# A change to a kernel

A Trainium2 kernel in raw Bass. Each change is traced through the code before it is run; then its result is given, and at the end why.

## The inputs

From the reference program:

~~~python
D_MODEL = 1024
BATCH = 1
SEQ = 256
DEPTH = 2
NUM_MIXERS = 4
RMS_EPS = 1e-6
ROPE_THETA = 500000.0
ATTN_BLOCK = 128
SSM_D_INNER = 2 * D_MODEL
SSM_HEAD_DIM = 64
SSM_N_HEADS = SSM_D_INNER // SSM_HEAD_DIM
SSM_D_STATE = 128
SSM_N_GROUPS = 8
SSM_CONV = 4
SSM_CHUNK = 128
SSM_BC_DIM = SSM_N_GROUPS * SSM_D_STATE
SSM_CONV_DIM = SSM_D_INNER + 2 * SSM_BC_DIM
SSM_IN_COLS = SSM_D_INNER + SSM_CONV_DIM + SSM_N_HEADS
SSM_DT_MIN = 0.001
SSM_DT_MAX = 0.1
MLA_N_HEADS = 16
MLA_Q_LORA = 3 * D_MODEL // 8
MLA_KV_LORA = D_MODEL // 4
MLA_NOPE_DIM = 128
MLA_ROPE_DIM = 64
MLA_V_DIM = 128
MLA_QK_DIM = MLA_NOPE_DIM + MLA_ROPE_DIM
MLA_WIDTH = MLA_N_HEADS * MLA_V_DIM
MLA_IN_COLS = MLA_Q_LORA + MLA_KV_LORA + MLA_ROPE_DIM + MLA_WIDTH
FOX_N_HEADS = 16
FOX_HEAD_DIM = 128
FOX_WIDTH = FOX_N_HEADS * FOX_HEAD_DIM
FOX_IN_COLS = 3 * FOX_WIDTH + FOX_N_HEADS + FOX_WIDTH
FOX_F_BIAS_MEAN = 3.0
DIL_CONFIGS = ((128, 1), (512, 4), (2048, 16))
DIL_N_HEADS = 8
DEPTH_2 = 1
def setup_inputs(seed=0):
    out = dict(first_inputs(seed))
    for name, value in second_inputs(seed + 1).items():
        if name != "x":
            out[name + "_2"] = value
    return out
def setup_inputs(seed=0):
    import zlib
    import numpy as np
    out = dict(_drawn_inputs(seed))
    spreads = {}
    factors = {'ssm_D': 5.974,
     'ssm_norm_w': 3.597,
     'mla_q_norm_w': 8.0,
     'mla_kv_norm_w': 8.0,
     'cmp_pos_k_2': 64.0,
     'cmp_pos_v_2': 23.49,
     'conv_b_2': 3.808,
     'conv_ln_g_2': 2.893,
     'conv_ln_b_2': 8.0,
     'b_conv_out_2': 4.987,
     'ffn_conv_b_2': 4.095,
     'g_ple_2': 21.632}
    for name, (base, spread) in spreads.items():
        noise = np.random.default_rng([zlib.crc32(name.encode()), seed]).standard_normal(out[name].shape)
        drawn = base * np.exp(spread * noise) if base else spread * noise
        out[name] = __import__('jax').numpy.asarray(drawn.astype(out[name].dtype))
    for name, factor in factors.items():
        out[name] = (out[name] * factor).astype(out[name].dtype)
    return out
~~~

## The kernel

This version passes the check below. Parts that the changes do not touch are left out, as marked.

~~~python
from contextlib import ExitStack
import numpy as np
import concourse.bass as bass
from concourse import mybir
P = 128
T = 256
TB = T // P
DM = 1024
KD = DM // P
EPS = 1e-6
SSM_DI, SSM_H, SSM_G, SSM_N = 2048, 32, 8, 128
SSM_PAIRS = SSM_DI // P
# ... lines 13 to 25 left out
KF = FF // P
# ... lines 27 to 43 left out
def weight_jobs():
    r = np.arange
    jobs = []
    def add(name, array, cols, consumer, kind="F", rows=None):
        jobs.append((name, array, np.asarray(cols), rows, kind, consumer))
# ... lines 49 to 123 left out
    for i in range(KF):
        add(f"fg{i}", "w_up_2", i * P + r(P), "dve")
        add(f"fv{i}", "w_up_2", FF + i * P + r(P), "dve")
    for n in range(KD):
        add(f"fd{n}", "w_down_2", n * P + r(P), "dve")
# ... lines 129 to 133 left out
    return jobs
def conv_tile(c):
    return c + SSM_PAIRS if c < 16 else c - 16
K_OF = {"ssm_in_w": 8, "ssm_out_w": 16, "mla_in_w": 8, "mla_uq_w": 3, "mla_ukv_w": 2, "mla_out_w": 16,
        "w_in_2": 8, "w_cmp_k1_2": 16, "w_cmp_v1_2": 16, "w_cmp_k2_2": 2, "w_cmp_v2_2": 2, "w_conv_out_2": 4,
        "w_o_nsa_2": 4, "w_out_2": 8, "w_up_2": 8, "w_down_2": KF, "w_ple_gate_2": 8, "w_ple_2": 2}
class Job:
    def __init__(self, name, kind, kt, wide, out, consumer, used):
        self.name, self.kind, self.kt, self.wide, self.out = name, kind, kt, wide, out
        self.consumer, self.used = consumer, used
        self.n_out = TB if kind == "V" else 1
        self.blocks = kt * wide
        self.at = [None] * kt
# ... lines 147 to 151 left out
SPLIT = {f"{name}0": [(f"{name}{n}", k0, k1) for k0, k1 in ((0, SO_EARLY), (SO_EARLY, 16)) for n in range(SO_FIRST)]
         for name in ("so", "mo")}
def plan():
    jobs, block, out = {}, 0, 0
# ... lines 156 to 158 left out
    for name, array, cols, _, kind, consumer in weight_jobs():
        kt, wide = K_OF[array], len(cols) // P
        j = jobs[name] = Job(name, kind, kt, wide, out, consumer, used[consumer])
# ... lines 162 to 167 left out
        elif not any(name == n for split in SPLIT.values() for n, _, _ in split):
            parts.append((name, 0, kt))
    last_use = {}
    for name, k0, k1 in parts:
        j = jobs[name]
        block += -block % j.wide
        for k in range(k0, k1):
# ... lines 175 to 178 left out
    for s, (name, k) in sorted(last_use.items()):
        j = jobs[name]
        if k == j.kt - 1:
# ... lines 182 to 185 left out
    return jobs, freed, done_with, releases, -(-block // BLK)
def output_banks(jobs):
    ring, bank, left_by = 0, [], []
    for j in jobs.values():
# ... lines 190 to 206 left out
CONST_COLS = {"ident": 0, "swap": 128, "mask_s": 256, "mask_t": 384, "cmp_add": 768, "cmp_ok": 896,
              "cos": 1024, "sin": 1280}
N_CONST = 1536
def build(nc, slabs_dram, vec_dram, const_dram, x_dram, p_dram, out_dram):
    f32, f32r, bf16, i32 = mybir.dt.float32, mybir.dt.float32r, mybir.dt.bfloat16, mybir.dt.int32
    ALU, ACT, AX = mybir.AluOpType, mybir.ActivationFunctionType, mybir.AxisListType
    jobs, freed, done_with, releases, n_slabs = plan()
    bank, left_by = output_banks(jobs)
    VC, n_vec = vector_columns()
    ctx = ExitStack()
    with ctx:
# ... lines 218 to 236 left out
        ident_b = sb("ident_b", [P, P], bf16)
        mask_s = sb("mask_s", [P, P], bf16)
        cmp_add = sb("cmp_add", [P, P], bf16)
        start_at(0)
        ones = sb("ones", [P, P])
        sqsum = sb("sqsum", [P, 2, T])
        late = sb("late", [P, T])
        ident = cst[:, 0:128]
# ... lines 245 to 265 left out
        uh, ul = ar("uh", [KD, T], f32r), ar("ul", [KD, T], f32r)
# ... lines 267 to 326 left out
        ffh, ffl = ar("ffh", [KF, T], f32r), ar("ffl", [KF, T], f32r)
# ... lines 328 to 365 left out
        def wait(eng, name, value):
            if value > 0:
                eng.wait_ge(sem(name), value)
        class Norm:
            count = squares = adds = scaled = parts = 0
            def __init__(self, src, kt, width, gain, ready, hi=None, lo=None, out=None, sqb=None, summed=False,
                         late=False, squared=True, groups=1, pool_low=False):
                self.src, self.kt, self.width, self.gain, self.ready = src, kt, width, gain, ready
                self.hi, self.lo, self.out, self.summed, self.late = hi, lo, out, summed, late
# ... lines 375 to 382 left out
                Norm.squares += kt if squared else 0
                Norm.adds += kt - 1 if summed and squared else 0
                Norm.scaled += 1 if late else kt
                Norm.parts += kt if hi else 0
        tile_of = lambda t: (lambda k: t[:, k, :])
        def evac(name):
            return lambda k: (f"{freed[jobs[f'{name}{k}'].out][0]}_evac", freed[jobs[f"{name}{k}"].out][1])
        sum_acc = PS_M
        into_u = dict(hi=tile_of(uh), lo=tile_of(ul), summed=True, late=True)
        n_ssm = Norm(tile_of(h), 8, DM, "norm0", lambda k: (f"x_in{k // LOAD_TILES}", 16), **into_u)
        n_grp = []
        for g in range(SSM_G - 1):
            last = g == SSM_G - 2
            n_grp.append(Norm((lambda k, g=g: gb[:, (2 * g + k) % 4, :]), 4 if last else 2, 256, ("ssm_nw", 2 * g),
                              (lambda k, g=g: ("gated", 2 * g + k + 1)),
                              (lambda k, g=g: ynh[:, 2 * g + k, :]), (lambda k, g=g: ynl[:, 2 * g + k, :]),
                              sqb=(lambda k, g=g: sq[:, (2 * g + k) % 8, :]), groups=2 if last else 1,
                              pool_low=True))
        n_mla = Norm(tile_of(h), 8, DM, "norm1", evac("so"), **into_u)
        n_kv = Norm(tile_of(ckr), 2, MLA_KV, "kvnorm", evac("ckv"), tile_of(ckh), tile_of(ckl),
                    sqb=lambda k: sq[:, 4 + k, :])
        n_q = Norm(tile_of(cqr), 3, MLA_Q, "qnorm", evac("cq"), tile_of(cqh), tile_of(cql))
        n_fin1 = Norm(tile_of(h), 8, DM, "final1", evac("mo"), out=tile_of(h), summed=True, squared=False)
        n_mix = Norm(tile_of(h), 8, DM, None, evac("mo"), sqb=lambda k: sq[:, 2 * (k % 4):2 * (k % 4) + 2, :], **into_u)
        n_mix.sum, n_mix.col, n_mix.root, n_fin1.root = sqsum[:, 1, :], TB, late_tok, root1
        n_fin1.t0, n_fin1.a0, n_mix.left, n_mix.read = n_mix.t0, n_mix.a0, n_fin1.left, n_fin1.read
        n_mix.d0, n_fin1.d0 = n_fin1.d0, n_fin1.d0 + 1
        n_mix.spread, n_fin1.spread = n_fin1.i, n_mix.i
        n_fin1.rstd = PS_TR[:, T:2 * T]
        n_ln = Norm(tile_of(ccv), CONV_CT, CONV_CT * P, "ln_g", lambda k: ("ln_centred", 1), out=lambda k: sq[:, k, :],
                    sqb=lambda k: sq[:, 4 + k, :])
        n_ffn = Norm(tile_of(h), 8, DM, "g_ffn", evac("wo"), **into_u)
        n_ple = Norm(tile_of(h), 8, DM, "g_ple", evac("fd"), **into_u)
        n_fin2 = Norm(tile_of(h), 8, DM, "g_final", lambda k: ("ple_added", k + 1), out=tile_of(outb), summed=True)
        def gain(n, k):
            if n is n_mix:
                return gain12[:, k:k + 1]
            name, at = n.gain if isinstance(n.gain, tuple) else (n.gain, 0)
            return v(name, at + k)
        def slab_cols(s):
            return BLK * DT_COLS if s == 0 else SLAB
        block = ctx.enter_context(nc.Block())
        @block.sync
        def _(sp_):
            for s in range(n_slabs):
                if s == 0:
                    sp_.dma_start(h[:, 0:LOAD_TILES, :], x_dram[:, 0:LOAD_TILES, :]).then_inc(sem("x_in0"), 16)
                    sp_.dma_start(vec[:, 0:FIRST_COLS], vec_dram[:, 0:FIRST_COLS]).then_inc(sem("gain_in"), 16)
                elif s == 1:
                    for i in range(LOAD_TILES, KD, LOAD_TILES):
                        sp_.dma_start(h[:, i:i + LOAD_TILES, :], x_dram[:, i:i + LOAD_TILES, :])\
                            .then_inc(sem(f"x_in{i // LOAD_TILES}"), 16)
                elif s == 4:
                    sp_.dma_start(cst[:], const_dram).then_inc(sem("const_in"), 16)
                    sp_.dma_start(vec[:, FIRST_COLS:], vec_dram[:, FIRST_COLS:]).then_inc(sem("vec_in"), 16)
                wait(sp_, "wl_ready", s - RAW_RING + 1)
                n = slab_cols(s)
                sp_.dma_start(raw[:, s % RAW_RING, 0:n], slabs_dram[s][:, 0:n]).then_inc(sem(f"slab_in{s % RAW_RING}"), 16)
                if s == jobs["fg8"].slab0:
                    wait(sp_, "dve_evac", freed[jobs["wo7"].out][1])
                    sp_.dma_start(pin[:], p_dram).then_inc(sem("p_in"), 16)
            for k in (0, 2, FINAL_DVE, 4):
                if k < FINAL_DVE:
                    sp_.wait_ge(sem("norm_scaled"), n_fin2.d0 + k + STORE_TILES)
                else:
                    sp_.wait_ge(sem("final_rest"), KD - FINAL_DVE)
                sp_.dma_start(out_dram[:, k:k + STORE_TILES, :], outb[:, k:k + STORE_TILES, :])\
                    .then_inc(sem("stored"), 16)
            sp_.wait_ge(sem("stored"), 16 * (KD // STORE_TILES))
        @block.gpsimd
        def _(pool):
            pool.wait_ge(sem("wl_ready"), FIRST_SLABS)
            for s in range(FIRST_SLABS, n_slabs):
                pool.wait_ge(sem("wh_ready"), s + 1)
                nc.gpsimd.tensor_tensor(wl[:, s % PART_RING, :], raw[:, s % RAW_RING, :],
                                        wh[:, s % PART_RING, :].bitcast(f32), ALU.subtract).then_inc(sem("wl_ready"), 1)
                for g, n in enumerate(n_grp[:-1]):
                    if s == jobs["sz0"].slab0 + 2 * g + 8:
                        pool.wait_ge(sem("norm_sq"), n.t0 + 2)
                        nc.gpsimd.tensor_tensor(n.sqb(0), n.sqb(0), n.sqb(1), ALU.add).then_inc(sem("sq_paired"), 1)
                for g, n in enumerate(n_grp):
                    if s == jobs["sz0"].slab0 + min(2 * g + 10, 2 * SSM_G + 5):
                        for k in range(n.kt):
                            pool.wait_ge(sem("norm_hi"), n.p0 + k + 1)
                            nc.gpsimd.tensor_tensor(n.lo(k), n.sqb(k), n.hi(k).bitcast(f32), ALU.subtract)\
                                .then_inc(sem("norm_lo"), 1)
            pool.wait_ge(sem("final_copy"), 1)
            for k in range(FINAL_DVE, KD):
                pool.wait_ge(sem("final_gain"), k - FINAL_DVE + 1)
                nc.gpsimd.tensor_tensor(outb[:, k, :], outb[:, k, :], late[:], ALU.mult).then_inc(sem("final_rest"), 1)
# ... lines 473 to 481 stand in the diff
                        who, n = freed[left_by[o]]
                        wait(pe, f"{who}_evac", n)
# ... lines 484 to 489 stand in the diff
                    b = j.at[k]
                    s = b // BLK
                    if s == 1 and b % BLK < BLK // 2:
                        pe.wait_ge(sem("wl_half"), 1)
                    elif s >= seen[0]:
                        pe.wait_ge(sem("wl_ready"), s + 1)
                        seen[0] = s + 1
                    c = (b % BLK) * width
                    w_h = wh[:, s % PART_RING, c:c + n_cols]
                    w_l = wl[:, s % PART_RING, c:c + n_cols]
                    for t, o in enumerate(outs):
                        first, last = k == 0, k == j.kt - 1
                        if j.kind == "F":
                            a_h, a_l = hi(k), lo(k)
                            res = o[0:width, 0:a_h.shape[-1]]
                            nc.tensor.matmul(res, w_h, a_h, start=first, stop=False)
                            nc.tensor.matmul(res, w_l, a_h, start=False, stop=False)
                            ins = nc.tensor.matmul(res, w_h, a_l, start=False, stop=last)
                        else:
                            rows = slice(t * P, (t + 1) * P)
                            a_h, a_l = hi(k)[:, rows], lo(k)[:, rows]
                            res = o[:, 0:n_cols]
                            nc.tensor.matmul(res, a_h, w_h, start=first, stop=False)
                            nc.tensor.matmul(res, a_h, w_l, start=False, stop=False)
                            ins = nc.tensor.matmul(res, a_l, w_h, start=False, stop=last)
                        if last:
                            ins.then_inc(sem("proj_done"), 1)
                    if (name, k) in releases:
                        ins.then_inc(sem("slab_done"), 1)
            def norm_sum(n):
                wait(pe, "norm_scaled", n.left)
                if n.summed:
                    pe.wait_ge(sem("sq_added"), n.a0 + n.kt - 1)
                per = n.kt // n.groups
                for c in range(n.groups * TB):
                    g, b = divmod(c, TB)
                    for k in range(1) if n.summed else range(g * per, (g + 1) * per):
                        if b == 0 and not n.summed:
                            wait(pe, "norm_sq", n.t0 + k + 1)
                        src = n.sum if n.summed else n.sqb(k)
                        ins = nc.tensor.matmul(PS_M[:, n.col + c:n.col + c + 1], src[:, b * P:(b + 1) * P], ones[:, 0:1],
                                               start=n.summed or k == g * per, stop=n.summed or k == (g + 1) * per - 1)
                ins.then_inc(sem("norm_sum"), 1)
            def group_sum(g):
                n = n_grp[g]
                wait(pe, "norm_scaled", n.left)
                pe.wait_ge(sem("sq_paired"), g + 1)
                for b in range(TB):
                    ins = nc.tensor.matmul(PS_M[:, n.col + b:n.col + b + 1], n.sqb(0)[:, b * P:(b + 1) * P], ones[:, 0:1],
                                           start=True, stop=True)
                ins.then_inc(sem("norm_sum"), 1)
            def norm_spread(n):
                pe.wait_ge(sem("norm_root"), n.i + 1)
                for b in range(n.groups * TB):
                    ins = nc.tensor.transpose(n.rstd[:, b * P:(b + 1) * P], n.root[:, b:b + 1].broadcast_to([P, P]), ident)
                ins.then_inc(sem("norm_spread"), 1)
            def norm(n):
                norm_sum(n)
                norm_spread(n)
            def parts_ready(n):
                return lambda k: wait(pe, "norm_lo", n.p0 + k + 1)
            def parts_then_sum(*norms):
                def ready(k):
                    wait(pe, "norm_lo", norms[-1].p0 + k + 1)
                    if k == KD - 1:
                        for n in norms:
                            norm_sum(n)
                return ready
            u = lambda k: uh[:, k, :]
            u_lo = lambda k: ul[:, k, :]
            pe.wait_ge(sem("memset"), 2)
            for _ in range(WARM_UP):
                nc.tensor.matmul(PS_TR[:, 0:P], ones[:], ones[:], start=True, stop=True)
            project("dt", u, u_lo, parts_ready(n_ssm))
            for c in range(SSM_CT):
                project(f"xbc{c}", u, u_lo)
                if c == 0:
                    norm_sum(n_ssm)
                elif c == 1:
                    pe.wait_ge(sem("const_in"), 16)
                    norm_spread(n_ssm)
                if c == 19:
                    pe.wait_ge(sem("dt_scan"), 8)
                    pe.wait_ge(sem("masks"), 1)
                    for i, src in enumerate((dtT, acr)):
                        for b in range(TB):
                            o = PS_TR[:, (2 * i + b) * SSM_H:(2 * i + b + 1) * SSM_H]
                            ins = nc.tensor.transpose(o, src[0:SSM_H, b * P:(b + 1) * P], ident[0:SSM_H, 0:SSM_H])
                    ins.then_inc(sem("dt_tr"), 1)
            def x_transpose(j):
# ... lines 580 to 583 left out
                for b in range(TB):
                    ins = nc.tensor.transpose(PS_TR[:, b * P:(b + 1) * P], xs[:, j, b * P:(b + 1) * P], ident)
                ins.then_inc(sem("x_tr"), 1)
            def decay_pair(hd):
                for e in range(2):
# ... lines 589 to 591 left out
                    for c in (0, 2):
                        nc.tensor.matmul(PS_S[e][:, c * P:(c + 1) * P], mask_s[:], ident_b[:], start=c == 0, stop=False,
# ... lines 594 to 618 left out
            project("sz0", u, u_lo)
            decay_pair(0)
            for j in range(SSM_PAIRS - 1):
                project(f"sz{j + 1}", u, u_lo)
# ... lines 623 to 633 left out
            def so_part(n, k0, k1, between=()):
                def ready(k):
# ... lines 636 to 639 left out
                project_part(f"so{n}", tile_of(ynh), tile_of(ynl), k0, k1, ready)
# ... lines 641 to 648 left out
            for n in range(SO_FIRST, KD):
                project(f"so{n}", tile_of(ynh), tile_of(ynl))
            for i, n in enumerate(["ckv0", "ckv1", "cq0", "cq1", "cq2", "kr"]):
                project(n, u, u_lo, parts_then_sum(n_mla) if i == 0 else None)
# ... lines 653 to 657 left out
            project("mz0", u, u_lo)
            norm_sum(n_q)
            project("mz1", u, u_lo)
            def rope_swap(i):
                if i:
                    pe.wait_ge(sem("rope_copied"), i)
                else:
                    pe.wait_ge(sem("dve_evac"), freed[jobs["kr"].out][1])
# ... lines 666 to 670 left out
            for n in range(4):
                if n == 1:
                    wait(pe, "gated", SSM_PAIRS)
                project(f"v{n}", tile_of(ckh), tile_of(ckl), parts_ready(n_kv) if n == 0 else None)
                if n == 0:
                    norm_spread(n_q)
            for i in range(8):
                project(f"qr{i}", tile_of(cqh), tile_of(cql), parts_ready(n_q) if i == 0 else None)
                if i:
                    rope_swap(i)
            def scores(p):
                wait(pe, "act_evac", freed[jobs[f"qn{2 * p + 1}"].out][1])
# ... lines 683 to 692 left out
                for e in range(2):
# ... lines 694 to 696 left out
                    for d in (0, 2):
                        ins = nc.tensor.matmul(PS_S[e][:, d * P:(d + 1) * P], ident_b[:], mask_s[:], start=False,
                                               stop=True, skip_group_check=True)
                    ins.then_inc(sem("score"), 1)
            def prob_transpose(hd):
# ... lines 702 to 705 left out
                for c in range(3):
                    ins = nc.tensor.transpose(PS_TR[:, c * P:(c + 1) * P], pn[:, hd % 2, c * P:(c + 1) * P], ident)
                ins.then_inc(sem("prob_tr"), 1)
            def values(hd):
# ... lines 710 to 713 left out
                elif hd == 1:
                    wait(pe, "norm_scaled", n_q.d0 + n_q.kt)
# ... lines 716 to 719 left out
            def head_proj(hd):
                project(f"kn{hd}", tile_of(ckh), tile_of(ckl))
                project(f"qn{hd}", tile_of(cqh), tile_of(cql))
# ... lines 723 to 726 left out
            for p in range(MLA_H // 2 - 1):
                for hd in (2 * p, 2 * p + 1):
                    head_proj(hd + 2)
                    project(f"mz{hd + 2}", u, u_lo)
# ... lines 731 to 734 left out
            def mo_part(n, k0, k1, between=()):
                def ready(k):
# ... lines 737 to 740 left out
                project_part(f"mo{n}", tile_of(ogh), tile_of(ogl), k0, k1, ready)
# ... lines 742 to 747 left out
            for n in range(SO_FIRST, KD):
                project(f"mo{n}", tile_of(ogh), tile_of(ogl))
            for i in range(CONV_CT):
                project(f"cg{i}", u, u_lo, parts_then_sum(n_fin1, n_mix) if i == 0 else None)
# ... lines 752 to 755 left out
                project(f"cv{i}", u, u_lo)
# ... lines 757 to 759 left out
            for n in ["kvc0", "kvc1", "nq0", "nq1", "nq2", "nq3", "ks", "kw", "vsw", "gates",
                      f"mg{GATES_BEFORE[0]}"]:
                project(n, u, u_lo)
            wait(pe, "norm_scaled", n_fin1.d0 + KD)
            wait(pe, "gates_sig", 1)
            for b in range(TB):
                ins = nc.tensor.transpose(PS_TR[:, b * P:(b + 1) * P], gT[:, b * P:(b + 1) * P], ident)
            ins.then_inc(sem("gates_tr"), 1)
            project("hk", tile_of(cxh), tile_of(cxl), lambda k: pe.wait_ge(sem("cmp_lo"), 1))
            for n in GATES_BEFORE[1:3]:
                project(f"mg{n}", u, u_lo)
            project("hv", tile_of(cxh), tile_of(cxl))
            project(f"mg{GATES_BEFORE[3]}", u, u_lo)
            pe.wait_ge(sem("act_evac"), freed[jobs["hv"].out][1])
            pe.wait_ge(sem("gates_read"), 1)
            for n in range(2):
                ins = nc.tensor.transpose(PS_TR[:, n * P:(n + 1) * P], hg[:, n * P:(n + 1) * P], ident)
            ins.then_inc(sem("cmp_hid_tr"), 1)
            project(f"mg{GATES_BEFORE[4]}", u, u_lo)
            for i, s in enumerate("kv"):
                project(f"c{s}", (lambda k, i=i: hgh[:, k, 64 * i:64 * i + 64]), (lambda k, i=i: hgl[:, k, 64 * i:64 * i + 64]),
                        lambda k: pe.wait_ge(sem("cmp_hid_lo"), 1))
            project(f"mg{GATES_BEFORE[5]}", u, u_lo)
            pe.wait_ge(sem("act_evac"), freed[jobs["cv"].out][1])
            nc.tensor.transpose(PS_TR[:, 0:P], vcT[:, :], ident).then_inc(sem("vc_tr"), 1)
            def conv_mean():
                pe.wait_ge(sem("conv_tap"), CONV_CT * (CONV_TAPS + 1))
                for k in range(CONV_CT):
                    ins = nc.tensor.matmul(conv_avg, ones[:], ccv[:, k, :], start=k == 0, stop=k == CONV_CT - 1)
                ins.then_inc(sem("ln_sum"), 1)
            def cmp_scores(j):
# ... lines 791 to 795 left out
                nc.tensor.matmul(cmp_logits, ident_b[:], cmp_add[:], start=False, stop=True,
                                 skip_group_check=True).then_inc(sem("cmp_score"), 1)
            def pair_scores(p):
                j, ty = divmod(p, 2)
                if p == 0:
                    for n in ("nq3", "ks", "kw"):
                        wait(pe, "dve_evac", freed[jobs[n].out][1])
                    wait(pe, "masks", 2)
                    wait(pe, "prob_norm", MLA_H)
                wait(pe, "nprob_norm", 2 * p)
                key = (ksT, kwT)[ty]
                for b in range(TB):
                    cols = slice(0, P) if b == 0 else slice(P, 3 * P)
                    for g in range(NSA_G):
                        r_ = slice(64 * g, 64 * g + 64)
                        nc.tensor.matmul(PS_S[g][:, cols], nq[r_, j, b * P:(b + 1) * P], key[r_, 0:(b + 1) * P],
                                         start=b == 0, stop=False, skip_group_check=True)
                for g in range(NSA_G):
                    for d in (0, 2):
                        ins = nc.tensor.matmul(PS_S[g][:, d * P:(d + 1) * P], ident_b[:], mask_n[:], start=False,
                                               stop=True, skip_group_check=True)
                    ins.then_inc(sem("nscore"), 1)
            def unit_transpose(x):
                wait(pe, "nprob_norm", x + 1)
                wait(pe, "nprob_tr_read", x)
                if x == 0:
                    wait(pe, "vc_read", 1)
                for c in range(3):
                    ins = nc.tensor.transpose(PS_TR[:, c * P:(c + 1) * P], npn[:, x % 4, c * P:(c + 1) * P], ident)
                ins.then_inc(sem("nprob_tr"), 1)
            def pair_accumulate(p):
                j, ty = divmod(p, 2)
                wait(pe, "nprob_tr_read", 2 * p + 2)
                if ty == 0:
                    wait(pe, "natt_lo", j)
                    pe.wait_ge(sem("ln_centred"), 1)
                for b in range(TB):
                    for g in range(NSA_G):
                        vcol = slice(ty * P + 64 * g, ty * P + 64 * g + 64)
                        ins = nc.tensor.matmul(PS_Y[64 * g:64 * g + 64, b * P:T], vsw[:, b, vcol],
                                               npT[:, g, b * T:T + b * P], start=ty == 0 and b == 0, stop=False,
                                               skip_group_check=True)
                ins.then_inc(sem("nvalue"), 1)
            def cmp_transpose(j):
                wait(pe, "cmp_prob", j + 1)
                nc.tensor.transpose(cmp_turned, cpn[:, :], ident).then_inc(sem("cmp_tr"), 1)
            def cmp_values(j):
                wait(pe, "cmp_tr_read", j + 1)
                for b in range(TB):
                    ins = nc.tensor.matmul(PS_Y[:, b * P:(b + 1) * P], vc[:, b, :], cpT[:], start=False, stop=b == 1,
                                           skip_group_check=True)
                ins.then_inc(sem("natt"), 1)
            cmp_scores(0)
            pair_scores(0)
            project(f"mg{GATES_BEFORE[6]}", u, u_lo)
            project(f"mg{GATES_BEFORE[7]}", u, u_lo)
            cmp_transpose(0)
            conv_mean()
            pair_scores(1)
            def sum_at_four(k):
                if k == 4:
                    pe.wait_ge(sem("cmp_tr_read"), 1)
                    norm_sum(n_ln)
            for x in range(NSA_UNITS):
                j, p = x // 4, x // 2
                unit_transpose(x)
                if x in CONV_BETWEEN:
                    project(f"yb{CONV_BETWEEN[x]}", tile_of(cnh), tile_of(cnl),
                            (lambda k: wait(pe, "conv_lo", k + 1)) if CONV_BETWEEN[x] == 0 else None)
                if x in GATES_BETWEEN:
                    project(f"mg{GATES_BETWEEN[x]}", u, u_lo, sum_at_four if x == 0 else None)
                if x == 1:
                    norm_spread(n_ln)
                elif x % 4 == 2 and j:
                    cmp_transpose(j)
                if x % 2:
                    pair_accumulate(p)
                    if p + 2 < NSA_UNITS // 2:
                        pair_scores(p + 2)
                if x % 4 == 3:
                    cmp_values(j)
                if x % 4 == 3 and j + 1 < NSA_J:
                    if j == 0:
                        pe.wait_ge(sem("conv_silu"), CONV_CT)
                    cmp_scores(j + 1)
            for n in range(KD):
# ... lines 882 to 894 stand in the diff
                if n == 1:
                    norm_spread(n_ple)
                if n:
                    project(f"pw{n - 1}", tile_of(ph), tile_of(pl), (lambda k: wait(pe, "p_lo", 1)) if n == 1 else None)
            pe.wait_ge(sem("sq_added"), n_fin2.a0 + KD - 2)
            wait(pe, "norm_sq", n_fin2.t0 + KD)
            for b in range(TB):
                c = slice(b * P, (b + 1) * P)
                nc.tensor.matmul(PS_M[:, b:b + 1], n_fin2.sum[:, c], ones[:, 0:1], start=True, stop=False)
                ins = nc.tensor.matmul(PS_M[:, b:b + 1], n_fin2.sqb(KD - 1)[:, c], ones[:, 0:1], start=False, stop=True)
            ins.then_inc(sem("norm_sum"), 1)
            norm_spread(n_fin2)
            for b in range(TB):
                ins = nc.tensor.transpose(PS_TR[:, b * P:(b + 1) * P], root[:, b:b + 1].broadcast_to([P, P]), ident)
            ins.then_inc(sem("final_spread"), 1)
        @block.scalar
        def _(act):
            split = [0]
            chain = [0]
            def link(ins):
                chain[0] += 1
                ins.then_inc(sem("act_chain"), 1)
                act.wait_ge(sem("act_chain"), chain[0])
            def feed(name):
                feed_slabs(min(jobs[name].slab0 + PART_RING - 1, n_slabs - 1))
            def feed_slabs(last):
                while split[0] <= last:
                    s = split[0]
                    act.wait_ge(sem(f"slab_in{s % RAW_RING}"), 16 * (s // RAW_RING + 1))
                    if s >= PART_RING:
                        act.wait_ge(sem(done_with[s - PART_RING][0]), done_with[s - PART_RING][1])
                    n = slab_cols(s)
                    nc.scalar.activation(wh[:, s % PART_RING, 0:n], raw[:, s % RAW_RING, 0:n], ACT.Copy)\
                        .then_inc(sem("wh_ready"), 1)
                    split[0] += 1
            def output(name, t=0):
                feed(name)
                o = jobs[name].out + t
                act.wait_ge(sem("proj_done"), o + 1)
                return psum[bank[o]]
            def square(n, k):
                wait(act, *n.ready(k))
                nc.scalar.activation(n.sqb(k), n.src(k), ACT.Square).then_inc(sem("norm_sq"), 1)
            def squares(n):
                for k in range(n.kt):
                    square(n, k)
            def high(n, k):
                wait(act, *n.ready(k))
                nc.scalar.activation(n.hi(k), n.src(k), ACT.Copy, scale=gain(n, k)).then_inc(sem("norm_hi"), 1)
            def square_and_high(n, k):
                wait(act, *n.ready(k))
                if n is n_mix:
                    if k >= 4:
                        act.wait_ge(sem("sq_added"), n.a0 + max(1, k - 4))
                    pair = n.sqb(k) if k else sum_acc[:].rearrange("p (a t) -> p a t", a=2)
                    nc.scalar.activation(pair[:, 0, :], n.src(k), ACT.Square)
                    nc.scalar.activation(pair[:, 1, :], n.src(k), ACT.Square, scale=gain(n_fin1, k))\
                        .then_inc(sem("norm_sq"), 1)
                else:
                    nc.scalar.activation(n.sqb(k), n.src(k), ACT.Square).then_inc(sem("norm_sq"), 1)
                high(n, k)
            def feed_and_square(prefix, n):
                for k in range(KD):
                    feed(f"{prefix}{k}")
                    if k:
                        square_and_high(n, k - 1)
                square_and_high(n, KD - 1)
            def high_parts(n):
                for k in range(n.kt):
                    act.wait_ge(sem("norm_scaled"), n.d0 + k + 1)
                    nc.scalar.activation(n.hi(k), n.sqb(k), ACT.Copy).then_inc(sem("norm_hi"), 1)
            def first_halves():
                act.wait_ge(sem("slab_in1"), 16)
                nc.scalar.activation(wh[:, 1, 0:SLAB // 2], raw[:, 1, 0:SLAB // 2], ACT.Copy).then_inc(sem("wh_half"), 1)
                nc.scalar.activation(wh[:, 1, SLAB // 2:], raw[:, 1, SLAB // 2:], ACT.Copy).then_inc(sem("wh_ready"), 1)
                split[0] += 1
            act.wait_ge(sem("memset"), 2)
            link(nc.scalar.activation(sq[:, KD - 1, 0:1], ones[:, 0:1], ACT.Copy))
            act.wait_ge(sem("gain_in"), 16)
            high(n_ssm, 0)
# ... lines 975 to 989 left out
            nc.scalar.activation(ident_b[:], ident, ACT.Copy)
            nc.scalar.activation(mask_s[:], cst[:, 256:384], ACT.Copy)
# ... lines 992 to 996 left out
            act.wait_ge(sem("dve_evac"), freed[jobs["dt"].out][1])
# ... lines 998 to 1037 left out
            for j in range(SSM_PAIRS):
# ... lines 1039 to 1043 left out
                wait(act, "dve_evac", freed[jobs[f"sz{j - 2}"].out][1] if j >= 2 else 0)
                nc.scalar.activation(zb[:, j % 2, :], psum[bank[jobs[f"sz{j}"].out]][:, 0:T], ACT.Tanh, scale=0.5)\
# ... lines 1046 to 1096 left out
            for p in range(MLA_H // 2):
# ... lines 1098 to 1102 left out
                for hd in (2 * p, 2 * p + 1):
# ... lines 1104 to 1108 left out
                    act.wait_ge(sem("dve_evac"), freed[jobs[f"mz{hd}"].out][1])
# ... lines 1110 to 1115 left out
            def scaled_output(name):
                feed(name)
                act.wait_ge(sem("dve_evac"), freed[jobs[name].out][1])
# ... lines 1119 to 1181 left out
            def conv_tanh(k0):
                wait(act, "conv_silu", k0)
                for k in (k0, k0 + 1):
# ... lines 1185 to 1253 left out
            feed_and_square("wo", n_ffn)
# ... lines 1255 to 1259 left out
            def ff_high(i):
                act.wait_ge(sem("ff_gated"), i + 1)
                nc.scalar.activation(ffh[:, i, :], ff_gated(i), ACT.Copy).then_inc(sem("ff_hi"), 1)
# ... lines 1263 to 1272 left out
            feed_and_square("fd", n_ple)
# ... lines 1274 to 1286 left out
        def _(dve):
# ... lines 1288 to 1292 left out
            def output(name, t=0):
                o = jobs[name].out + t
# ... lines 1295 to 1297 left out
            def scaled(n, k):
                dst = n.out(k) if n.out else n.sqb(k)
                r_ = n.rstd if n.groups == 1 else n.rstd[:, k * n.groups // n.kt * T:][:, 0:T]
                stt(dst, n.src(k), gain(n, k), r_, ALU.mult, ALU.mult).then_inc(sem("norm_scaled"), 1)
            def low_part(n, k):
                dve.wait_ge(sem("norm_hi"), n.p0 + k + 1)
                tt(n.lo(k), n.sqb(k), n.hi(k).bitcast(f32), ALU.subtract).then_inc(sem("norm_lo"), 1)
# ... lines 1305 to 1343 left out
                tt(dst, o[0:rows, 0:T], late[0:rows, :], ALU.mult).then_inc(sem("dve_evac"), 1)
            def taken(name):
                dve.wait_ge(sem("dve_evac"), freed[jobs[name].out][1])
            def norm_tiles(n):
                dve.wait_ge(sem("norm_spread"), n.spread + 1)
                for k in range(n.kt):
# ... lines 1350 to 1352 left out
                if not n.out and not n.pool_low:
                    for k in range(max(0, n.kt - 2), n.kt):
# ... lines 1355 to 1358 left out
            def add_square(n, k):
# ... lines 1360 to 1368 left out
                last = n.kt - 2 if n is n_fin2 else n.kt - 1
                tt(total if k == last else acc, acc, n.sqb(k), ALU.add).then_inc(sem("sq_added"), 1)
            def late_low(n, k):
                dve.wait_ge(sem("norm_hi"), n.p0 + k + 1)
                stt(n.lo(k), n.src(k), gain(n, k), n.hi(k).bitcast(f32), ALU.mult, ALU.subtract)\
                    .then_inc(sem("norm_lo"), 1)
            nc.vector.memset(ones[:], 1.0).then_inc(sem("memset"), 1)
# ... lines 1376 to 1398 left out
            tt(sp[H, 1, :], sp[H, 0, :], step_neg, ALU.min).then_inc(sem("dve_evac"), 1)
# ... lines 1400 to 1480 left out
            for j in range(SSM_PAIRS):
# ... lines 1482 to 1491 left out
                stt(szb[:, j % 2, :], zb[:, j % 2, :], 1.0, psum[bank[jobs[f"sz{j}"].out]][:, 0:T],
                    ALU.add, ALU.mult).then_inc(sem("dve_evac"), 1)
# ... lines 1494 to 1501 left out
            gained_before = {n.i: KD * i for i, n in enumerate((n_mla, n_mix, n_ffn, n_ple))}
            def add_to_residual(prefix, n):
                gained = [PS_S[0][:, 0:T], PS_S[0][:, T:2 * T]]
                def low(k):
                    dve.wait_ge(sem("norm_hi"), n.p0 + k + 1)
                    dve.wait_ge(sem("gained"), gained_before[n.i] + k + 1)
                    tt(n.lo(k), gained[k % 2], n.hi(k).bitcast(f32), ALU.subtract).then_inc(sem("norm_lo"), 1)
                for k in range(KD):
                    o = output(f"{prefix}{k}")
                    tt(h[:, k, :], o[:, 0:T], h[:, k, :], ALU.add).then_inc(sem("dve_evac"), 1)
# ... lines 1512 to 1532 left out
                    tt(r2[:], o[:, 0:T], cos, ALU.mult).then_inc(sem("dve_evac"), 1)
# ... lines 1534 to 1636 left out
                tt(cpad[:, i, CONV_TAPS - 1:], o[:, 0:T], csg[:, i, :], ALU.mult).then_inc(sem("dve_evac"), 1)
# ... lines 1638 to 1642 left out
                stt(nq[:, j, :], o[:, 0:T], -NSA_D ** -0.5, late[:], ALU.mult, ALU.mult).then_inc(sem("dve_evac"), 1)
# ... lines 1644 to 1662 left out
                tt(key[:], o[:, 0:T], late[:], ALU.mult).then_inc(sem("dve_evac"), 1)
# ... lines 1664 to 1697 left out
            def conv_silu(k0):
                dve.wait_ge(sem("conv_tanh"), k0 + 2)
                for k in (k0, k0 + 1):
# ... lines 1701 to 1789 left out
            for n in range(KD):
# ... lines 1791 to 1794 left out
                tt(merge_gated(n), o[:, 0:T], gm[:, n, :], ALU.mult).then_inc(sem("dve_evac"), 1)
                if n:
                    merge_low(n - 1)
                dve.wait_ge(sem("dve_evac"), freed[jobs[f"ya{n}"].out][1])
                tt(merge_sum(n), merge_gated(n), mt[:, n, :], ALU.add).then_inc(sem("merged"), 1)
            merge_low(KD - 1)
            add_to_residual("wo", n_ffn)
# ... lines 1802 to 1818 left out
            def ff_gate(i):
                dve.wait_ge(sem("ff_gelu"), i + 1)
                dve.wait_ge(sem("ff_tap"), 2 * FF_TAPS * (i + 1))
                wait(dve, "ff_lo", i - 1)
                stt(ff_gated(i), ff_value_acc(i), v("fconv_b", 2 * i + 1), fge[:, i % 2, :],
                    ALU.add, ALU.mult).then_inc(sem("ff_gated"), 1)
            def ff_low(i):
                dve.wait_ge(sem("ff_hi"), i + 1)
                tt(ffl[:, i, :], ff_gated(i), ffh[:, i, :].bitcast(f32), ALU.subtract).then_inc(sem("ff_lo"), 1)
# ... lines 1828 to 1845 left out
            add_to_residual("fd", n_ple)
            for n in range(KD + 1):
                if n < KD:
                    wait(dve, "dve_evac", freed[jobs[f"pw{n - 2}"].out][1] if n >= 2 else 0)
                    take(f"pg{n}", psg[:, n % 2, :])
                if n:
# ... lines 1852 to 1854 left out
                    tt(pt[:], o[:, 0:T], psg[:, (n - 1) % 2, :], ALU.mult).then_inc(sem("dve_evac"), 1)
                    dve.wait_ge(sem("dve_evac"), freed[jobs[f"pw{n - 1}"].out][1])
# ... lines 1857 to 1888 left out
def pack_weights(inputs):
    jobs, _, _, _, n_slabs = plan()
    stream = np.zeros((n_slabs * BLK, P, P), np.float32)
    flat = {}
    for name, array, cols, rows, kind, _ in weight_jobs():
# ... lines 1894 to 1899 left out
        j = jobs[name]
        blocks = w.reshape(j.kt, P, j.wide, P).transpose(0, 2, 1, 3).reshape(j.blocks, P, P)
        for k in range(j.kt):
# ... lines 1903 to 1959 left out
~~~

## The check

Each version is built for the chip and then run in the instruction-level simulator with its race detector on. The run must end, and the outputs must be finite and agree with the reference within bounds. A version can fail by a data race, a semaphore race, a deadlock, NaN or inf, wrong values, a read of memory that it has not written, or a refusal by the build. The simulator fills memory that was never written with NaN and refuses most reads of bytes that still belong to an earlier tile.

## Change 1, to the kernel above

~~~diff
--- before.py
+++ after.py
@@ -473,9 +473,9 @@
         @block.tensor
         def _(pe):
             seen = [0]
-            def project(name, hi, lo, ready=None):
-                project_part(name, hi, lo, 0, jobs[name].kt, ready)
-            def project_part(name, hi, lo, k0, k1, ready=None):
+            def project(name, hi, lo, ready=None, lead=None):
+                project_part(name, hi, lo, 0, jobs[name].kt, ready, lead)
+            def project_part(name, hi, lo, k0, k1, ready=None, lead=None):
                 j = jobs[name]
                 for o in range(j.out, j.out + j.n_out):
                     if left_by[o] is not None and k0 == 0:
@@ -484,6 +484,8 @@
                 outs = [psum[bank[j.out + t]] for t in range(j.n_out)]
                 width = DT_COLS if name == "dt" else P
                 n_cols = j.wide * width
+                if lead:
+                    lead(outs[0])
                 for k in range(k0, k1):
                     if ready:
                         ready(k)
@@ -882,13 +884,26 @@
                 project(f"ya{n}", tile_of(onh), tile_of(onl), (lambda k: wait(pe, "natt_lo", k + 1)) if n == 0 else None)
             for n in range(KD):
                 project(f"wo{n}", tile_of(mh), tile_of(ml), (lambda k: wait(pe, "merge_lo", k + 1)) if n == 0 else None)
+            def one_turned(o):
+                nc.tensor.transpose(o[:, 0:P], ident, ident)
+            def one_column(o):
+                nc.tensor.matmul(o[:, 0:1], ident, ones[:, 0:1], start=True, stop=True)
+            def half_stream(o):
+                nc.tensor.matmul(o[:, 0:P], uh[:, 0, 0:P], ul[:, 0, 0:P], start=True, stop=True)
+            def eight_columns(o):
+                nc.tensor.matmul(o[:, 0:8], uh[:, 0, 0:P], ul[:, 0, 0:8], start=True, stop=True)
+            def half_precise(o):
+                nc.tensor.matmul(o[:, 0:P], ident_b[:], mask_s[:], start=True, stop=True)
+            leads = [one_turned, one_column, half_stream, eight_columns, half_precise]
             for i in range(KF):
-                project(f"fg{i}", u, u_lo, parts_then_sum(n_ffn) if i == 0 else None)
+                project(f"fg{i}", u, u_lo, parts_then_sum(n_ffn) if i == 0 else None,
+                        leads[(i + i // 5) % 5] if i > 1 else None)
                 project(f"fv{i}", u, u_lo)
                 if i == 0:
                     norm_spread(n_ffn)
             for n in range(KD):
-                project(f"fd{n}", tile_of(ffh), tile_of(ffl), (lambda k: wait(pe, "ff_lo", k + 1)) if n == 0 else None)
+                project(f"fd{n}", tile_of(ffh), tile_of(ffl), (lambda k: wait(pe, "ff_lo", k + 1)) if n == 0 else None,
+                        leads[n % 5])
             for n in range(KD + 1):
                 if n < KD:
                     project(f"pg{n}", u, u_lo, parts_then_sum(n_ple) if n == 0 else None)
~~~

### Trace

1. Hunks in order.
 - `project` and `project_part` gain `lead=None`, passed through positionally.
 - After `outs`, `width` and `n_cols` are set, and before the k loop, `if lead: lead(outs[0])` runs. It touches the first 2 KiB bank of the output.
 - Five lead functions are defined. They write `o[:, 0:P]`, `o[:, 0:1]` or `o[:, 0:8]`, and read `ident`, `ones`, `uh[:, 0, 0:P]`, `ul[:, 0, ...]`, `ident_b` and `mask_s`.
 - `fg{i}` gets `leads[(i + i // 5) % 5]` for i > 1, and `fd{n}` gets `leads[n % 5]` for all eight n. No semaphore is added or removed.

2. Other callers. The `so_part` and `mo_part` calls pass `ready` as the sixth argument and leave `lead` at None. Every other `project` call passes at most four arguments, so their emitted code is unchanged.

3. Is the output bank free when the lead writes? The lead sits after the loop holding `who, n = freed[left_by[o]]` and `wait(pe, f"{who}_evac", n)`, with `k0 == 0` for both fg and fd. The previous reader of that bank has therefore finished before the lead, under the same wait that protects the first real matmul. The bank question closes on that wait.

4. Does the lead's value leak into the result? The first real matmul has `start=first` with k == 0, on `o[0:128, 0:256]`. By the Trainium skill's page on PSUM, such a matmul clears the written bits over the whole bank in the quadrants it writes, and overwrites. Columns 0:128, 0:1 or 0:8 are all inside 0:256. The page on the tensor engine states that matmuls start and complete in program order, so the lead's write lands first. The numbers stay right.

5. Operand legality.
 - `one_turned`: fp32 `ident` against `ident` into an fp32 bank, the same kind of transpose as `norm_spread`.
 - `one_column`: fp32 stationary [128,128] with `ones[:, 0:1]`, the shape of `norm_sum`.
 - `half_stream` and `eight_columns`: both operands are f32r tiles, 128 or 8 moving columns, all within 512.
 - `half_precise`: `ident_b` and `mask_s` are both bf16 [P, P], a pair already multiplied in `scores`.
 Nothing here breaks a stated operand rule.

6. Who wrote those bytes? `ident` is a view of `cst`, loaded under `const_in`, which PE waits for at xbc1. It is still read by `norm_spread(n_fin2)` at the end. `ones` is set by memset, waited for at `memset` 2, and also read at the end. `ident_b` and `mask_s` are written by ACT early; whether an arena buffer later covers `mask_s` depends on left-out lines, so nothing is concluded there.

7. `uh` and `ul` in the fg leads. i = 2 gives index 2 (`half_stream`), i = 3 gives `eight_columns`, i = 4 gives `half_precise`, i = 5 gives (5+1)%5 = 1, `one_column`; i = 7 gives 8%5 = 3, `eight_columns`. The reads are of tile 0. Its n_ffn content was awaited at fg0 by `wait(pe, "norm_lo", norms[-1].p0 + k + 1)`. `norm_lo` follows `norm_hi` in DVE's `low`. The next writer of `uh` is n_ple, whose `ready(0)` is fd0's evacuation, and fd0 comes after all fg and fv on PE in program order. Those reads are ordered before any rewrite.

8. `uh` and `ul` in the fd leads. The indices for n = 0..7 are 0, 1, 2, 3, 4, 0, 1, 2. So fd2 runs `half_stream`, fd3 runs `eight_columns`, fd7 runs `half_stream`. All three read `uh[:, 0, 0:P]` plus columns of `ul[:, 0]`. Before the change, fd read only `ffh`/`ffl` and the weights, leaving u idle for refilling. Who refills it during fd?

9. `n_ple = Norm(tile_of(h), 8, DM, "g_ple", evac("fd"), **into_u)` has `hi=tile_of(uh)` and `lo=tile_of(ul)`. ACT runs `feed_and_square("fd", n_ple)`: feed fd0, feed fd1, then `square_and_high(n, 0)`. That ends in `high(n, 0)`, which writes `uh[:, 0, :]` after `wait(act, *n.ready(0))`, which is `dve_evac` at fd0's count. DVE then runs `low(0)` in `add_to_residual("fd", n_ple)`, writing `ul[:, 0, :]` after `norm_hi`.

10. Is ACT's write ordered after the fd2 lead's read? The write needs fd0 evacuated, which needs `proj_done` for fd0 only. Before it, ACT ran feed(fd1), which waits for the release of slabs up to fd1's `slab0 + PART_RING - 1 - PART_RING`, meaning slabs before fd1's first. Neither wait covers anything PE issues after fd1, so fd0 can be evacuated and `uh[:, 0]` overwritten while PE is still in fd1 or in the fd2 lead.

11. Is the read then ordered after the write? Before the fd2 lead, PE waits only for the evacuation of the bank's earlier output, which even for fd0 itself is the event that merely enables ACT's write. fd1's `wl_ready` waits concern slabs at or after fd1's `slab0`. The feed of fd1 covers `PART_RING` slabs from there, ahead of `square_and_high(n, 0)`; the ring size is unprinted, but `feed(name)` is written to cover a job. The lead comes before fd2's own slab waits. No `norm_hi` or `norm_lo` wait for n_ple appears on PE until pg0. Neither direction is ordered.

12. fd3's `eight_columns` has the same read. fd7 may gain order through a later DVE evacuation that follows `low(0)`, depending on hidden lines; it does not matter to the finding.

13. Could the overwrite do harm to values? The result of the lead is discarded by `start=True`, so outputs stay right and finite. No semaphore count changes, so neither a deadlock nor a semaphore race arises from the leads.

14. Weighing. Bank reuse, operand types and accumulation flags all hold. The fault met first is the fd2 lead: PE reads `uh[:, 0, 0:P]` (and `ul[:, 0, 0:P]`) while ACT's `high(n_ple, 0)` and DVE's `low(0)` write the same bytes, with no semaphore between. The race detector is expected to report it, although the product is thrown away.

Verdict before the run: it fails with a data race (chance of passing: 5 in 100).

### Result

The version failed with a data race.

~~~text
RaceCondition: Single-core race (core 0)
READ(uh_49) without proper synchronization with prior op WRITE(uh_49) which is Activation instruction #795, but this READ is only synchronized with Activation instructions through #790.
Prior Instruction I-10915 : ACT Activation wait:S[dve_evac]>=197 out=[dt.float32r@uh_49_set:[[2048, 128], [1, 256]]] in=[dt.float32@h_set:[[2048, 128], [1, 256]], 0, dt.float32@vec_set+591:[[607, 128], [1, 1]], 0] func=ActivationFunctionType.Copy  update:S[norm_hi]++1
Current Instruction I-8347 :  PE Matmult wait:S[dve_evac]>=196 out=[dt.float32@ps2_set:[[512, 128], [1, 128]]] in=[dt.float32r@ul_50_set:[[2048, 128], [1, 128]], dt.float32r@uh_49_set:[[2048, 128], [1, 128]]] start_tensor_calc=True stop_tensor_calc=True tile_size=(128, 128) tile_position=(0, 0) 
  Fi
~~~

## Trying a fix

Steps 8 to 11 found it: #795 (I-10915, `dve_evac` >= 197) is `high(n_ple, 0)` writing `uh`, and I-8347 (>= 196) is fd2's `half_stream`. fd3 and fd7 share the slip. Their leads need operands that stay settled throughout fd: `ffh` and `ffl`.

~~~diff
--- before.py
+++ after.py
@@ -889,8 +889,9 @@
             def one_column(o):
                 nc.tensor.matmul(o[:, 0:1], ident, ones[:, 0:1], start=True, stop=True)
+            lead_src = [uh, ul]
             def half_stream(o):
-                nc.tensor.matmul(o[:, 0:P], uh[:, 0, 0:P], ul[:, 0, 0:P], start=True, stop=True)
+                nc.tensor.matmul(o[:, 0:P], lead_src[0][:, 0, 0:P], lead_src[1][:, 0, 0:P], start=True, stop=True)
             def eight_columns(o):
-                nc.tensor.matmul(o[:, 0:8], uh[:, 0, 0:P], ul[:, 0, 0:8], start=True, stop=True)
+                nc.tensor.matmul(o[:, 0:8], lead_src[0][:, 0, 0:P], lead_src[1][:, 0, 0:8], start=True, stop=True)
             def half_precise(o):
                 nc.tensor.matmul(o[:, 0:P], ident_b[:], mask_s[:], start=True, stop=True)
@@ -902,4 +903,5 @@
                 if i == 0:
                     norm_spread(n_ffn)
+            lead_src[:] = [ffh, ffl]
             for n in range(KD):
                 project(f"fd{n}", tile_of(ffh), tile_of(ffl), (lambda k: wait(pe, "ff_lo", k + 1)) if n == 0 else None,
~~~

fd0 already waits for `ff_lo` 1, which follows `ff_hi` 1, so tile 0 of `ffh` and `ffl` is complete before the leads of fd2, fd3 and fd7. Each of those jobs then reads the same tile at k == 0, so no rewrite may come earlier. Types and shapes match, and no count moves. The remaining risk is fd4's `half_precise`, if a hidden buffer covers `mask_s` or `ident_b` by then. Chance of passing: 88 in 100.

The patched version passed the check.

The run confirms that tile 0 of `ffh` and `ffl` serves the fd leads, and that `half_precise` at fd4 raises no fault; the patched version was not run on a chip. The patch cures the fault, adds no wait and keeps every lead. It gives up only the u operands in fd. "fd3 and fd7 share the slip" is unproven for fd7: step 12 leaves open that it was already ordered.

## Why change 1 failed

The deciding rule, from the message and the code, is that even a discarded read needs ordering against a rewrite. Before the change fd read only `ffh`, `ffl` and the weights, so u was free for refilling. A chip run (not run) should keep its values: the first real matmul has `start=True` over columns 0:256, and by the Trainium skill's PSUM page that overwrites. Only the checker objects.

The trace in hindsight. The forecast was right, and steps 8 to 11 decided it. Step 6 left open whether `mask_s` survives, resting on left-out lines; the patched version still runs `half_precise` in its fg leads and at fd4, so a simulator pass supports those reads there. The same holds for the operand types of step 5. The message does not name the fd3 read of step 12, and it lists `ul_50` only as an operand and reports no race on it (step 14); in the patched version the fd leads read neither `uh` nor `ul`.

To carry over. When a throwaway matmul is added as a lead-in, list the buffers it reads and find who next rewrites them: a stage that did not use a tile before may be the one in which another engine refills it, and discarding the product does not order the read.
